# A change to a kernel

A Trainium2 kernel in Tile. Each change is traced through the code before it is run; then its result is given, and at the end why.

## The inputs

From the reference program:

~~~python
D_MODEL = 1024
BATCH = 1
SEQ = 512
DEPTH = 2
NORM_EPS = 1e-6
N_MOD = 6
Q_BLOCK = 128
NEG_INF = -1e30
SSD_HEADS = 16
SSD_HEAD_DIM = 64
SSD_INNER = SSD_HEADS * SSD_HEAD_DIM
SSD_STATE = 128
SSD_GROUPS = 2
SSD_CONV = 4
SSD_CONV_CH = SSD_INNER + 2 * SSD_GROUPS * SSD_STATE
SSD_CHUNK = 128
MLA_HEADS = 8
MLA_Q_RANK = 384
MLA_KV_RANK = 256
MLA_NOPE = 64
MLA_ROPE = 32
MLA_V = 64
ROPE_THETA = 10000.0
GLA_HEADS = 4
GLA_DK = 128
GLA_DV = 256
GLA_GATE_RANK = 16
GLA_GATE_NORM = 16.0
GLA_CHUNK = 64
NSA_HEADS = 8
NSA_GROUPS = 2
NSA_HEAD_DIM = 64
NSA_CMP_BLOCK = 32
NSA_CMP_STRIDE = 16
NSA_CMP_HIDDEN = 256
NSA_SEL_BLOCK = 64
NSA_N_SEL = 16
NSA_WINDOW = 512
NSA_FORCE = 1e4
FFN_HIDDEN = -(-8 * D_MODEL // (3 * 256)) * 256
L0_SIZES = (SSD_INNER, SSD_CONV_CH, SSD_HEADS, MLA_Q_RANK, MLA_KV_RANK, MLA_ROPE)
L0_IN = sum(L0_SIZES)
L0_CAT = SSD_INNER + MLA_HEADS * MLA_V
L1_IN = sum(L1_SIZES)
L1_CAT = GLA_HEADS * GLA_DV + NSA_HEADS * NSA_HEAD_DIM
DEPTH_2 = 1
def setup_inputs(seed=0):
    out = dict(first_inputs(seed))
    for name, value in second_inputs(seed + 1).items():
        if name != "x":
            out[name + "_2"] = value
    for name, value in third_inputs(seed + 2).items():
        if name != "x":
            out[name + "_3"] = value
    return out
def setup_inputs(seed=0):
    import zlib
    import numpy as np
    out = dict(_drawn_inputs(seed))
    spreads = {}
    factors = {'l0_q_a_norm_g': 3.103}
    for name, (base, spread) in spreads.items():
        noise = np.random.default_rng([zlib.crc32(name.encode()), seed]).standard_normal(out[name].shape)
        drawn = base * np.exp(spread * noise) if base else spread * noise
        out[name] = jnp.asarray(drawn.astype(out[name].dtype))
    for name, factor in factors.items():
        out[name] = (out[name] * factor).astype(out[name].dtype)
    return out
~~~

## The kernel

This version passes the check below. Parts that the changes do not touch are left out, as marked.

~~~python
import collections
from contextlib import ExitStack, contextmanager, nullcontext
import numpy as np
import concourse.bass as bass
import concourse.tile as tile
from concourse import mybir
from concourse._compat import with_exitstack
F32 = mybir.dt.float32
F32R = mybir.dt.float32r
I32 = mybir.dt.int32
U32 = mybir.dt.uint32
AF = mybir.ActivationFunctionType
# ... lines 13 to 20 left out
HALVES = (slice(0, T // 2), slice(T // 2, T))
# ... lines 22 to 37 left out
L0_SLOTS = dict(s4=18, xd=2, xdd=1, st=2)
# ... lines 39 to 42 left out
class Core:
    def __init__(self, ctx, tc, a, offs):
# ... lines 45 to 57 left out
        self.mark, self.st, self.pace = None, "a", None
    def load_consts(self, group, queue=None):
        self.consts(group, self.cpool.tile([128, self.a[group].shape[1]], F32, name=group), queue)
        if group == "vec":
            self.vec = self.groups.pop(group)
        else:
            self.ident = self.c("ident")
# ... lines 65 to 69 left out
    def consts(self, group, t=None, queue=None):
        if t is None:
            t = self.s4([128, self.a[group].shape[1]])
# ... lines 73 to 84 left out
    def nm(self, s):
        self.n += 1
        return f"{s}_{self.n}"
    @contextmanager
    def psum(self, **banks):
        with self.tc.tile_pool(name=self.nm("ps"), bufs=1, space=PSUM) as self.xpool:
# ... lines 91 to 98 left out
    def stream(self, st):
        was, self.st = self.st, st
        yield
        self.st = was
    def tmp(self, shape=(128, T), dt=F32):
        return self.spool.tile(list(shape), dt, tag="t" + self.st, name=self.nm("t" + self.st), bufs=self.tmps[self.st])
    def small(self, shape, tag="sm", bufs=8):
        tag += self.st
        return (self.spool if bufs == 1 else self.tpool).tile(list(shape), F32, tag=tag, name=self.nm(tag), bufs=bufs)
    def ps(self, shape=(128, T), st=None):
        st = st or self.st
        st = "a" if st == "d" else st
        return self.xpool.tile(list(shape), F32, tag="p" + st, name=self.nm("p" + st), bufs=self.banks[st])
    def pg(self):
        return self.pp.tile([128, T], F32, tag="pg", name=self.nm("pg"), bufs=2)
    def s4(self, shape=(128, 2, T), dt=F32, tag="s4"):
        return self.spool.tile(list(shape), dt, tag=tag, name=self.nm(tag), bufs=self.nslots[tag] if isinstance(self.nslots, dict) else self.nslots)
# ... lines 116 to 124 left out
    def h4(self, i, dt=F32):
        i %= 8
        t = self.hslots[i]
        if t is None or dt != F32R or t.dtype != F32R:
            self.hslots[i] = t = self.hpool.tile([128, 2, T], dt, tag=f"h{i}", name=self.nm("h"), bufs=1)
# ... lines 130 to 173 left out
    def wtiles(self, src, blocks):
        nc, n = self.nc, blocks * 128
        raw, hi, lo = (self.wpool.tile([128, 1024], dt, tag=t, name=self.nm(t), bufs=b)[:, :n] for t, dt, b in (("wraw", F32, WB[0]), ("whi", F32R, WB[1]), ("wlo", F32R, WB[1])))
        o = raw
        if len(src.shape) == 4:
            o, src = raw.rearrange("p (m k n) -> p m k n", m=src.shape[0], n=128), src.rearrange("m p k n -> p m k n")
        else:
            o = raw.rearrange("p (k n) -> p k n", k=src.shape[1])
# ... lines 182 to 185 left out
    def wload(self, w, m0, nm, k0, nk):
        out, per = [], max(1, 8 // nk)
        for m in range(0, nm, per):
            n = min(per, nm - m)
# ... lines 190 to 196 left out
        mm(ps, wh, xl, start=False, stop=False)
        self.mm_mark = mm(ps, wl, xh, start=False, stop=last)
        return i
    def gemm(self, w, x, evac, m0=0, nm=None, wide=False, tail=0):
        nm = w.shape[0] - m0 if nm is None else nm
        n = 0
        if wide:
            n = min(3 if getattr(x, "halved", False) else 4, nm)
            self.gemm_wide(w, x, evac, m0, n)
        for g in range(n, nm - tail, 2):
            self.gemm_group(w, x, evac, m0 + g, min(2, nm - tail - g))
        if tail:
            self.gemm_tail(w, x, evac, m0 + nm - tail, tail)
    def gemm_group(self, w, x, evac, m0, n):
        nk, at = w.shape[2], self.tc.cur_priority
        pss = [self.pg() for _ in range(n)]
# ... lines 213 to 220 left out
    def gemm_tail(self, w, x, evac, m0, n):
        nk = w.shape[2]
        ws = [self.wload(w, m0, n, k0, min(8, nk - k0)) for k0 in range(0, nk, 8)]
        hooks = {HOOK0: f for f in evac.chain}
        for half in HALVES:
            pss = [self.pg() if half.start == 0 or n == 1 else self.ps(st="a") for _ in range(n)]
# ... lines 227 to 239 left out
    def gemm_wide(self, w, x, evac, m0, n):
        nk = w.shape[2]
        pss = [self.pg() if i < 2 else self.ps(st="a") for i in range(n)]
        halves = HALVES if getattr(x, "halved", False) else [slice(0, T)]
# ... lines 244 to 268 left out
    def gemm_tok(self, w, x, evac, n0=0, n=None):
        nc = self.nc
        nk, at = w.shape[1], self.tc.cur_priority
        n = w.shape[2] if n is None else n
        pss = [self.pg() if j < 2 else self.ps(st="a") for j in range(4)]
# ... lines 274 to 291 left out
    def split(self, hi, lo, src, scale=None):
# ... lines 293 to 300 left out
    def sq_acc(self, acc, src, first, scale=1.0):
# ... lines 302 to 304 left out
        else:
            s = self.tmp()[:, : src.shape[-1]]
# ... lines 307 to 314 left out
    def pow_rstd(self, p, n, eps, pool=False):
        nc = self.nc
        w = p.shape[-1]
# ... lines 318 to 324 left out
        for _ in range(3):
# ... lines 326 to 335 left out
    def bcast_to(self, p, r, j0):
        for j in range(j0, j0 + r.shape[-1]):
            self.nc.tensor.matmul(p[:, j * 128 : j * 128 + 128], r[:, j - j0 : j - j0 + 1].to_broadcast([128, 128]), self.ident, start=True, stop=True)
# ... lines 339 to 349 left out
    def norm_h(self, r, x, gain, shift=None, update=None, h=None, half=slice(0, T)):
# ... lines 351 to 353 left out
        for k in range(KD):
# ... lines 355 to 365 left out
            else:
                self.mark = nc.scalar.activation(hi, t, AF.Identity, bias=shift(k))
                nc.vector.scalar_tensor_tensor(lo, t, shift(k), hi.bitcast(F32), ALU.add, ALU.subtract)
        return h
    def set_rows(self, h):
        if getattr(h, "rtok", None) is not None:
            h.rows = self.spool.tile([128, T], F32, name=self.nm("rows"))
# ... lines 373 to 394 left out
        evac, after = end()
# ... lines 396 to 400 left out
def _cols(w, idx):
    idx = np.asarray(idx)
    assert len(idx) % 128 == 0
    k = w.shape[0] // 128
# ... lines 405 to 408 left out
def _all(w):
    return _cols(w, np.arange(w.shape[1]))
def _tok(w):
    return _f(w.reshape(-1, 128, w.shape[1]).transpose(1, 0, 2))
def _pv(a):
    return a.reshape(-1, 128).T
def _rows(a, at, n=128):
    out = np.zeros((n, a.shape[1] if a.ndim > 1 else 1), a.dtype)
    out[at : at + a.shape[0]] = a.reshape(a.shape[0], -1)
    return out
def _taps(w):
    t, c = w.shape
# ... lines 421 to 432 left out
WEIGHTS = {
    "xT": lambda i: _f(i["x"][0].T.reshape(8, 128, 512).transpose(1, 0, 2)),
    "pos": lambda i: _f(i["positions"]),
# ... lines 436 to 564 left out
CST = {
    "ident": _grid(lambda p, u: p == u, 128),
    "ones": _grid(lambda p, u: p >= 0, 1),
    "rows": _grid(lambda p, u: u // 4 == u % 4, 16),
    "mhalf": _grid(lambda p, u: np.full(p.shape, -0.5), 1),
# ... lines 570 to 607 left out
def _offsets(parts):
    out, at = {}, 0
    for name, a in parts.items():
        out[name] = (at, a.shape[1])
        at += a.shape[1]
# ... lines 613 to 622 left out
class Layer0:
    def l0_rope(self, tab):
        nc = self.nc
        pi = self.tmp(dt=I32)
        nc.scalar.dma_start(pi, self.a["pos"].partition_broadcast(128))
# ... lines 628 to 642 left out
    def conv_evac(self, out, ps, w, taps, bias=None):
        nc = self.nc
        if bias is None:
            nc.scalar.activation(out, ps, AF.Copy, scale=w(taps - 1))
        else:
            nc.scalar.activation(out, ps, AF.Identity, scale=w(taps - 1), bias=bias)
        for s in range(1, taps):
            nc.vector.scalar_tensor_tensor(out[:, s:], ps[:, : T - s], w(taps - 1 - s), out[:, s:], ALU.mult, ALU.add)
    def silu_half(self, out, u):
        nc = self.nc
        t = self.tmp()[:, : u.shape[-1]]
        nc.scalar.activation(t, u, AF.Tanh)
        nc.vector.scalar_tensor_tensor(out, t, 1.0, u, ALU.add, ALU.mult)
    def softplus(self, out, x, shape):
        nc = self.nc
        e = self.tmp(shape)
        nc.scalar.activation(e, x, AF.Abs)
        nc.scalar.activation(e, e, AF.Exp, scale=-1.0)
        nc.scalar.activation(e, e, AF.Ln, bias=1.0)
        nc.vector.scalar_tensor_tensor(out, x, 0.0, e, ALU.max, ALU.add)
    def scan128(self, out, x):
        for t in (slice(c, c + 128) for c in range(0, T, 128)):
            self.nc.vector.tensor_tensor_scan(out[:, t], self.c("rst128")[: x.shape[0]], x[:, t], 0.0, ALU.mult, ALU.add)
    def attn_scores(self, q, k, w, bias, l, m=None):
        nc = self.nc
        s = self.ps()
        nc.tensor.matmul(s[:, :w], q, k, start=True, stop=True)
        p = self.tmp()
        m = self.small([128, 1], tag="m") if m is None else m
        nc.vector.tensor_tensor_reduce(p[:, :w], s[:, :w], bias, -1.0, 3e38, ALU.add, ALU.min, m)
        nc.scalar.activation(p[:, :w], p[:, :w], AF.Exp, bias=m, scale=-1.0, accum_out=l)
        return p
    def attn_pv(self, o, p, w, v, even=True):
        nc = self.nc
        nb = w // 128
        pt = self.ps()
        for b in range(nb):
            nc.tensor.transpose(pt[:, b * 128 : b * 128 + 128], p[:, b * 128 : b * 128 + 128], self.ident)
        st = self.tmp()
        if even:
            nc.scalar.activation(st[:, :w], pt[:, :w], AF.Copy)
        else:
            nc.vector.tensor_copy(st[:, :w], pt[:, :w])
        for b in range(nb):
            nc.tensor.matmul(o, st[:, b * 128 : b * 128 + 128], v(b), start=b == 0, stop=b == nb - 1)
    def pipeline(self, units, steps=1):
        live = []
        for u in [*units, *[None] * steps]:
            live = [g for g in [u, *live] if g is not None and next(g, live) is not live]
        assert not live
# ... lines 693 to 695 left out
    def l0_body(self, h, end):
# ... lines 697 to 707 left out
        def ev_a(m, ps):
# ... lines 709 to 721 left out
            else:
                nc.scalar.activation(dtr, ps[:16], AF.Identity, bias=self.v("l0_dtb")[:16])
# ... lines 724 to 775 left out
        ev, after = end()
# ... lines 777 to 780 left out
    def l0_attention(self, qh, kh, vt):
        nc = self.nc
        po, l = {}, {}
        def unit(i, hd):
            w, blk = 128 * (i + 1), slice(i * 128, i * 128 + 128)
            if hd == 0:
                po[i], l[i] = self.ps(), self.small([128, 8], tag="l")
            p = self.attn_scores(qh(hd)[:, blk], kh(hd)[:, :w], w, self.c("cmask")[:, T - w :], l[i][:, hd : hd + 1])
            yield
            self.attn_pv(po[i][:, hd * 64 : hd * 64 + 64], p, w, lambda b: vt(b)[:, hd * 64 : hd * 64 + 64], hd % 2)
            if hd == 7:
                li, o = l.pop(i), po.pop(i)
                nc.vector.tensor_scalar(li, li, 1e-30, None, ALU.max)
                nc.vector.reciprocal(li, li)
                ot = self.tmp()
                nc.vector.tensor_mul(ot.rearrange("p (h d) -> p h d", d=64), o.rearrange("p (h d) -> p h d", d=64), li.unsqueeze(2).to_broadcast([128, 8, 64]))
                self.attn_out(qh, ot, blk)
        self.pipeline(unit(i, hd) for i in range(4) for hd in range(8))
    def attn_out(self, out, ot, blk):
        nc = self.nc
        p = self.ps()
        for j in range(4):
            nc.tensor.transpose(p[:, j * 128 : j * 128 + 128], ot[:, j * 128 : j * 128 + 128], self.ident)
# ... lines 804 to 806 left out
    def l0_ssd(self, xbc, zs, misc, cs, fill):
# ... lines 808 to 811 left out
        nc.scalar.activation(al, self.v("l0_alog")[:16], AF.Exp)
        nc.vector.tensor_scalar(adt, dt, al, -1.0, ALU.mult, ALU.mult)
        self.scan128(cs, adt)
        pt = self.ps()
        for c in range(4):
            nc.tensor.transpose(pt[:, c * 16 : c * 16 + 16], dt[:, c * 128 : c * 128 + 128], self.ident[:16, :16])
            nc.tensor.transpose(pt[:, 64 + c * 16 : 80 + c * 16], cs[:, c * 128 : c * 128 + 128], self.ident[:16, :16])
        dc = misc[:, 64:192]
        nc.vector.tensor_copy(dc, pt[:, :128])
        dtT, csT = (dc[:, i * 64 : i * 64 + 64].rearrange("p (c h) -> p c h", h=16) for i in range(2))
        pl = self.ps()
        nc.tensor.matmul(pl[:, :64], self.ident[:, 127:128].to_broadcast([128, 128]), dc[:, 64:], start=True, stop=True)
        ecl, dec = misc[:, 192:256], misc[:, 256:320]
        nc.scalar.activation(ecl, pl[:, :64], AF.Exp)
        nc.vector.tensor_sub(dec, pl[:, :64], dc[:, 64:])
        nc.scalar.activation(dec, dec, AF.Exp)
# ... lines 828 to 831 left out
        def chunk(c):
            blk = slice(c * 128, c * 128 + 128)
# ... lines 834 to 836 left out
            for g in range(2):
                nc.tensor.matmul(p[:, g * 128 : g * 128 + 128], xbc(8 + g)[:, blk], xbc(10 + g)[:, blk], start=True, stop=True)
                if c < 3:
                    nc.tensor.transpose(p[:, 256 + g * 128 : 384 + g * 128], xbc(8 + g)[:, blk], self.ident)
# ... lines 841 to 843 left out
            for q in range(2):
                p = self.ps()
                for i in range(4):
                    self.pe_mark = nc.tensor.transpose(p[:, i * 128 : i * 128 + 128], xbc(q * 4 + i)[:, blk], self.ident)
# ... lines 848 to 851 left out
        def state(c):
            bg, xdd, new = bgs[c], xdds.pop(c), self.s4([128, 1024], tag="st")
# ... lines 854 to 856 left out
            for g in range(2):
                gs = slice(g * 512, g * 512 + 512)
# ... lines 859 to 864 left out
        def unit(c, b):
            blk, g = slice(c * 128, c * 128 + 128), b // 2
            if b == 0:
                fill(c)
                if c < 3:
                    state(c)
            if b == 2 and c < 3:
                chunk(c + 1)
            bc = self.ps()
            for i in range(4):
                hd = 4 * b + i
                nc.tensor.matmul(bc[:, i * 128 : i * 128 + 128], self.ident[:16, hd : hd + 1].to_broadcast([16, 128]), cs[:, blk], start=True, stop=True)
            e = self.tmp()
            nc.vector.tensor_sub(by4(e), by4(bc), csT[:, c, 4 * b : 4 * b + 4].unsqueeze(2).to_broadcast([128, 4, 128]))
            nc.vector.tensor_scalar(e, e, 0.0, None, ALU.min)
            nc.scalar.activation(e, e, AF.Exp)
            nc.vector.tensor_mul(by4(e), by4(e), bgs[c][:, g * 128 : g * 128 + 128].unsqueeze(1).to_broadcast([128, 4, 128]))
            if c:
                ce = self.tmp()
                nc.scalar.activation(ce, bc, AF.Exp)
                nc.gpsimd.tensor_tensor(by4(ce), by4(ce), xbc(10 + g)[:, blk].unsqueeze(1).to_broadcast([128, 4, 128]), op=ALU.mult)
            yield
            yp = self.pg()
            for i in range(4):
                hd = 4 * b + i
                o = yp[(i % 2) * 64 : (i % 2) * 64 + 64, (i // 2) * 128 : (i // 2) * 128 + 128]
                nc.tensor.matmul(o, xds[c][:, hd * 64 : hd * 64 + 64], e[:, i * 128 : i * 128 + 128], start=True, stop=c == 0)
                if c:
                    self.pe_mark = nc.tensor.matmul(o, sts[c - 1][:, hd * 64 : hd * 64 + 64], ce[:, i * 128 : i * 128 + 128], start=False, stop=True)
            for i in range(2):
                y = xbc(2 * b + i)[:, blk]
                nc.vector.scalar_tensor_tensor(y, y, self.v("l0_dskip", 2 * b + i), yp[:, i * 128 : i * 128 + 128], ALU.mult, ALU.add)
            if c == 3:
                nc.vector.tensor_tensor(xbc.pair(b), xbc.pair(b), zs.pair(b), op=ALU.mult)
        chunk(0)
        self.pipeline(unit(c, b) for c in range(4) for b in range(4))
class Layer1:
# ... lines 902 to 904 left out
    def l1_body(self, h, end):
# ... lines 906 to 911 left out
        nq, kv, gqk, gg, bs = self.fa(), self.fa(), self.fa(), self.fa(), self.fa()
# ... lines 913 to 932 left out
        self.gla_decays(bs, glr, gk2)
# ... lines 934 to 938 left out
        gv = [self.s4([128, 1024]) for _ in range(4)]
# ... lines 940 to 945 left out
        self.gla(bs, gqk, gv, gg)
# ... lines 947 to 952 left out
        ev, after = end()
# ... lines 954 to 973 left out
    def l1_compress(self, r, w1, hs):
        nc = self.nc
        pss = self.ps()
        for k0 in (0, 8):
            for m in range(2):
                raw = self.wpool.tile([128, 8, 128], F32, tag="wraw", name=self.nm("wc"), bufs=WB[0])
# ... lines 980 to 988 left out
    def nsa_prep(self, glr, wins):
# ... lines 990 to 993 left out
        hk, hv = (misc[:, 384 + 0 : 512].rearrange("p (m n) -> p m n", m=2) for _ in range(2))
        nc.vector.tensor_scalar(glr[32:56], glr[32:56], 0.5, 0.5, ALU.mult, ALU.add)
        p = self.ps()
        for i in range(4):
            nc.tensor.transpose(p[:, i * 24 : i * 24 + 24], glr[32:56, i * 128 : i * 128 + 128], self.ident[32:56, 32:56])
# ... lines 999 to 1015 left out
        for q in range(4):
            r = slice(q * 32, q * 32 + 32)
            nc.vector.tensor_copy(vc[r, :, q * 64 : q * 64 + 64], p[r, :128].rearrange("p (g d) -> p g d", d=64))
        yield gt, kc, vc
    def nsa(self, nq, kv, vt, gt, kc, vc):
        nc = self.nc
        cd = self.c("cdist").rearrange("p (i n) -> p i n", n=32)
        ots, pos, ls = self.fa(), {}, {}
        def compressed(i):
            blk = slice(i * 128, i * 128 + 128)
            ps = [self.ps(), self.ps()]
            for j in range(4):
                for g in range(2):
                    r = slice(g * 64, g * 64 + 64)
# ... lines 1030 to 1038 left out
            nc.scalar.activation(sc, sc, AF.Exp)
            yield
            nc.vector.tensor_reduce(l, sc, axis=AX.X, op=ALU.add)
            pt = self.ps()
            for g in range(2):
                nc.tensor.transpose(pt[:, g * 128 : g * 128 + 128], sc[:, g * 4 : g * 4 + 4].rearrange("p h n -> p (h n)"), self.ident)
            st = self.tmp()
            nc.vector.tensor_copy(st[:, :256], pt[:, :256])
            po = self.ps()
            for g in range(2):
                nc.tensor.matmul(po[:, g * 256 : g * 256 + 256], st[:, g * 128 : g * 128 + 128], vc[:, g], start=True, stop=True)
            self.nsa_gate(ots(i), po, l, gt[:, i], 0, None)
        def full(i, b, j):
            w, blk = 128 * (i + 1), slice(i * 128, i * 128 + 128)
            if j == 0:
                ls[i, b] = self.small([128, 8], tag="l")
            s, p = [self.ps() for _ in range(2)], [self.tmp() for _ in range(2)]
            m, ms = self.small([128, 2], tag="m"), self.small([128, 2], tag="m")
            for g in range(2):
                r = slice(g * 64, g * 64 + 64)
                nc.tensor.matmul(s[g][:, :w], nq(j)[r, blk], kv(2 + b)[r, :w], start=True, stop=True)
            for g in range(2):
                nc.vector.tensor_tensor_reduce(p[g][:, :w], s[g][:, :w], self.c("ndist")[:, T - w :], -1.0, 3e38, ALU.add, ALU.min, m[:, g : g + 1])
            nc.vector.tensor_mul(ms, m, self.c("slope")[:, j::4])
            for g in range(2):
                h = 4 * g + j
                nc.scalar.activation(p[g][:, :w], p[g][:, :w], AF.Exp, bias=ms[:, g : g + 1], scale=-(2.0 ** -(h + 1)), accum_out=ls[i, b][:, h : h + 1])
            yield
            if j == 0:
                pos[i, b] = self.ps()
            for g in range(2):
                h = 4 * g + j
                self.attn_pv(pos[i, b][:, h * 64 : h * 64 + 64], p[g], w, lambda kb: vt[:, kb, b * 128 + g * 64 : b * 128 + g * 64 + 64], g)
            if j == 3:
                self.nsa_gate(ots(i), pos.pop((i, b)), ls.pop((i, b)), gt[:, i], 1 + b, ots(i))
# ... lines 1074 to 1078 left out
        self.pipeline(units)
# ... lines 1080 to 1088 left out
    def gla_decays(self, bs, glr, gk2):
        nc, es = self.nc, []
        for hd in range(4):
# ... lines 1092 to 1094 left out
            nc.scalar.activation(bs(hd), p, AF.Identity, bias=self.v("l1_bgk", hd))
            nc.scalar.activation(e, bs(hd), AF.Abs)
            last = nc.scalar.activation(e, e, AF.Exp, scale=-1.0)
            es.append(e)
        with self.tc.issue_after(last.ins):
            for e in es:
                nc.scalar.activation(e, e, AF.Ln, bias=1.0)
        for hd, e in enumerate(es):
            nc.vector.scalar_tensor_tensor(e, bs(hd), 0.0, e, ALU.min, ALU.subtract)
            self.scan128(bs(hd), e)
    def gla(self, bs, gqk, gv, gg):
# ... lines 1106 to 1111 left out
        def level(hd, lev):
            b, q, k = bs(hd), gqk(hd), gqk(4 + hd)
# ... lines 1114 to 1116 left out
            if lev < 7:
# ... lines 1118 to 1124 left out
                nc.scalar.activation(f, f, AF.Exp, scale=-S)
                for x, s in ((k, slice(0, hs)), (q, slice(hs, 2 * hs))):
# ... lines 1127 to 1130 left out
            if lev == 7:
                for c in range(4):
                    nc.tensor.matmul(ch(pa, c), ch(k, c), ch(q, c), start=True, stop=True)
                nc.vector.tensor_mul(at, c4(pa), self.ident.unsqueeze(1).to_broadcast([128, 4, 128]))
# ... lines 1135 to 1140 left out
        def across(hd):
            b, q, k = bs(hd), gqk(hd), gqk(4 + hd)
# ... lines 1143 to 1145 left out
            nc.scalar.activation(qe, b, AF.Exp, scale=S)
# ... lines 1147 to 1150 left out
            nc.scalar.activation(kd, kd, AF.Exp, scale=-S)
# ... lines 1152 to 1154 left out
            for c in range(3):
                nc.tensor.transpose(ch(pk, c), ch(kd, c), self.ident)
            nc.scalar.activation(kt[:, :384], pk[:, :384], AF.Copy)
            st = self.h4(3 * hd + 2).rearrange("p a t -> p (a t)")[:, :768].rearrange("p (c v) -> p c v", c=3)
            for c in range(3):
                p = self.ps()
                nc.tensor.matmul(p[:, :256], ch(kt, c), gv[c][:, hd * 256 : hd * 256 + 256], start=True, stop=True)
                if c == 0:
                    nc.scalar.activation(st[:, 0], p[:, :256], AF.Copy)
                else:
                    nc.vector.scalar_tensor_tensor(st[:, c], st[:, c - 1], eb[:, c : c + 1], p[:, :256], ALU.mult, ALU.add)
            yield
            sq = []
            for v in range(2):
                o = self.ps()
                for c in range(4):
                    nc.tensor.matmul(ch(o, c), gv[c][:, hd * 256 + v * 128 : hd * 256 + v * 128 + 128], ch(at, c), start=True, stop=c == 0)
                    if c:
                        nc.tensor.matmul(ch(o, c), st[:, c - 1, v * 128 : v * 128 + 128], ch(qe, c), start=False, stop=True)
# ... lines 1174 to 1183 left out
        for hd in range(4):
            units += [level(hd, lev) for lev in (7, *range(7))] + [across(hd)]
        self.pipeline(units, 2)
class Block2:
# ... lines 1188 to 1191 left out
    def b2_values(self, h):
        nc = self.nc
        def ev(j, ps):
            t = self.tmp()
            nc.scalar.activation(t, ps, AF.Copy)
            nc.scalar.dma_start(self.vd[:, j * 128 : j * 128 + 128].rearrange("g t n -> t g n"), t.rearrange("p (g n) -> p g n", g=2))
        self.gemm_tok(self.a["b2_v"], self.tok(h), ev, 256, 512)
# ... lines 1199 to 1201 left out
    def b2_body(self, h, end):
# ... lines 1203 to 1234 left out
                self.split(sc.hi(j), sc.lo(j), c)
        sc, tmps = self.parts(), {}
        self.b2_attention(w, h, at)
        with self.stream("d"):
            for j in range(B2_J, 6):
                conv(j)
        self.gemm(w, h, ev_sc, 24, 18)
        mx, gates = self.fa(), {}
        def ev_g(i, ps):
            gates[i % 2] = t = self.tmp()
            nc.scalar.activation(t, ps, AF.Tanh, scale=0.5)
        def ev_b(b, m, first=False):
            def f(_, ps):
                t = gates[b]
                o = mx(m) if first else t
                nc.vector.scalar_tensor_tensor(o, t, 1.0, ps, ALU.add, ALU.mult)
                if not first:
                    nc.gpsimd.tensor_tensor(mx(m), mx(m), t, op=ALU.add)
            return f
        for m in range(KD):
            self.gemm(w, h, ev_g, 42 + 2 * m, 2)
            self.gemm(a["b2_attn"], at, ev_b(0, m, True), m, 1)
            self.gemm(a["b2_sc"], sc, ev_b(1, m), m, 1)
        cf = self.parts()
        self.b2_conf_norm(cc, cf)
        for m in range(0, KD, 2):
            self.gemm(w, h, ev_g, 58 + m, 2)
            self.gemm(a["b2_conf"], cf, lambda i, ps: ev_b(i % 2, i)(i, ps), m, 2)
        mh = self.parts()
        for m in range(KD):
            nc.scalar.activation(mh.hi(m), mx(m), AF.Copy, scale=0.5)
            nc.vector.scalar_tensor_tensor(mh.lo(m), mx(m), 0.5, mh.hi(m).bitcast(F32), ALU.mult, ALU.subtract)
        ev, after = end()
        self.gemm(a["b2_o"], mh, ev, wide=True)
        with self.stream("b"):
            return after()
    def b2_conv(self, out, x, j):
        nc = self.nc
        tap = lambda i: self.v("b2_cw", j * 31 + i)
        nc.scalar.activation(out, x, AF.Identity, scale=tap(30), bias=self.v("b2_cb", j))
        for s in range(1, 31):
            nc.vector.scalar_tensor_tensor(out[:, s:], x[:, : T - s], tap(30 - s), out[:, s:], ALU.mult, ALU.add)
    def b2_conf_norm(self, cc, cf):
        nc = self.nc
        m = self.small([128, 8], tag="rs")[:, :4]
        nc.vector.tensor_scalar(m, self.tok_sums([cc(j) for j in range(6)]), 1.0 / 768, None, ALU.mult)
        mu, acc = self.bcast_tok(m), self.tmp()
        for j in range(6):
            nc.vector.tensor_sub(cc(j), cc(j), mu)
            self.sq_acc(acc, cc(j), j == 0)
        r = self.rstd([acc], 768)
        hg = self.small([128, 12], tag="hg", bufs=1)
        nc.vector.tensor_scalar(hg[:, :6], self.v("b2_lg"), 0.5, None, ALU.mult)
        nc.vector.tensor_scalar(hg[:, 6:], self.v("b2_lb"), 0.5, None, ALU.mult)
        for j in range(6):
            u = cc(j)
            nc.vector.tensor_mul(u, u, r)
            nc.scalar.activation(u, u, AF.Identity, scale=hg[:, j : j + 1], bias=hg[:, 6 + j : 7 + j])
            self.silu_half(u, u)
            self.split(cf.hi(j), cf.lo(j), u)
    def b2_attention(self, w, h, at):
        nc, a = self.nc, self.a
        ml = self.small([128, 2, 3, 4, 4], tag="ml", bufs=1)
        nm, ls = ml[:, 0], ml[:, 1]
        ob, qs, ks, vs, bs, pos = [], [], [], [], [], {}
        def project(g):
            q, k, v, bias = self.s4(), self.s4(), self.s4([128, 4, 256]), self.s4([128, 4, 256])
            for l, t in ((qs, q), (ks, k), (vs, v), (bs, bias)):
                l.append(t)
            def ev(m, ps):
                i = (m - 12) % 4
                o = (q, k)[i // 2][:, i % 2]
                if g:
                    o, ps = o.rearrange("p (r l) -> p r l", r=4), ps.rearrange("p (l r) -> p r l", r=4)
                nc.scalar.activation(o, ps, AF.Copy, scale=1.0 if i // 2 else 0.125)
            self.gemm(w, h, ev, 12 + 4 * g, 4)
            if g:
                nc.sync.dma_start(v, self.vd[g - 1].rearrange("(l r) n -> l r n", r=4))
            else:
                self.gemm_tok(a["b2_v"], self.tok(h), lambda j, ps: nc.scalar.activation(v[:, j], ps, AF.Copy), 0, 256)
# ... lines 1315 to 1343 stand in the diff
        nc = self.nc
        ml = [self.s4() for _ in range(3)]
        mt, lt = [t[:4, 0] for t in ml], [t[:4, 1] for t in ml]
        for src, dst in ((nm, mt), (ls, lt)):
            for g in range(3):
                p = self.ps()
                for j in range(4):
                    nc.tensor.transpose(p[:4, j * 128 : j * 128 + 128], src[:, g, j], self.ident)
                o, i = dst[g], p[:4]
                if g:
                    o, i = o.rearrange("p (l r) -> p r l", r=4), i.rearrange("p (r l) -> p r l", r=4)
                nc.vector.tensor_copy(o, i)
        mm = self.tmp([4, T])
        nc.vector.tensor_tensor(mm, mt[0], mt[1], op=ALU.min)
        nc.vector.tensor_tensor(mm, mm, mt[2], op=ALU.min)
        for g in range(3):
            nc.vector.tensor_sub(mt[g], mm, mt[g])
            nc.scalar.activation(mt[g], mt[g], AF.Exp)
            nc.vector.tensor_mul(lt[g], lt[g], mt[g])
        nc.vector.tensor_add(mm, lt[0], lt[1])
        nc.vector.tensor_add(mm, mm, lt[2])
        nc.vector.reciprocal(mm, mm)
        p = self.ps()
        for g in range(3):
            nc.vector.tensor_mul(mt[g], mt[g], mm)
            for j in range(4):
                i = g * 16 + j * 4
                nc.tensor.transpose(p[:, i : i + 4], self.b2_sub(mt[g], g, j), self.ident[:4, :4])
        cf = self.small([128, 48], tag="cf", bufs=1)
        nc.vector.tensor_copy(cf, p[:, :48])
        for g in range(3):
            o = ob[g].rearrange("p j (h d) -> p (j h) d", d=64)
            nc.vector.tensor_mul(o, o, cf[:, g * 16 : g * 16 + 16].unsqueeze(2).to_broadcast([128, 16, 64]))
        for f in range(2):
            p = self.ps()
            for g in range(3):
                for j in range(4):
                    nc.tensor.matmul(self.b2_sub(p, g, j), ob[g][:, j, f * 128 : f * 128 + 128], self.ident, start=g + j == 0, stop=g == 2, skip_group_check=True)
            self.split(at.hi(f), at.lo(f), p)
class Block3:
    def shift_evac(self, out, ps, i):
        nc = self.nc
        nc.scalar.activation(out, ps, AF.Copy, scale=self.omu[:, i : i + 1])
        nc.vector.scalar_tensor_tensor(out[:, 1:], ps[:, : T - 1], self.v("b3_mu", i), out[:, 1:], ALU.mult, ALU.add)
    def head_tok(self, src):
        nc = self.nc
        p = self.ps()
        for j in range(4):
            nc.tensor.matmul(p[:, 2 * j : 2 * j + 2], src[:, j * 128 : j * 128 + 128], self.c("hsel"), start=True, stop=True)
        return p[:, :8]
    def head_rstd(self, src, n, eps):
        return self.head_bcast(self.pow_rstd(self.head_tok(src), n, eps))
    def head_bcast(self, r):
        nc = self.nc
        e = self.tmp()
        nc.vector.tensor_copy(e.rearrange("p (a b) -> p a b", b=64), r.unsqueeze(2).to_broadcast([128, 8, 64]))
        p = self.ps()
        for j in range(4):
            sl = slice(j * 128, j * 128 + 128)
            nc.tensor.matmul(p[:, sl], e[:, sl], self.ident, start=True, stop=True)
        return p
    def slots(self, tile, x):
        v = tile.rearrange("p (d e) s t -> p e d s t", e=2)
        return [v[:, e, :, x(e)] for e in range(2)]
    def halves(self, ap):
        v = ap.rearrange("p (d e t) -> p e d t", e=2, t=64)
        return [v[:, e] for e in range(2)]
    def b3_mixer(self, h, end):
        with self.phase("b3", *B3_RES):
            return self.b3_body(h, end)
    def b3_body(self, h, end):
        nc, a = self.nc, self.a
        self.set_rows(h)
        w = a["b3_in"]
        for g in ("cst3", "cst3b"):
            n = a[g].shape[1]
            self.consts(g, self.spool.tile([128, -(-n // 128) * 128], F32, name=g)[:, :n])
        sm = self.small([128, 128], tag="b3", bufs=1)
        self.omu, oka, hw, half = sm[:, :14], sm[:, 14:18], sm[:, 18:66], sm[:, 66:78]
        nc.vector.tensor_scalar(self.omu, self.v("b3_mu"), -1.0, 1.0, ALU.mult, ALU.add)
# ... lines 1424 to 1432 left out
        def ev_s(m, ps):
            if m == 0:
                nc.gpsimd.memset(ab, 0.0)
                nc.scalar.activation(ab[:4], ps[:4], AF.Identity, bias=self.v("b3_dtb")[:4])
# ... lines 1437 to 1449 left out
        ry, gq = self.fa(), [self.fa() for _ in range(3)]
# ... lines 1451 to 1502 left out
        ev, after = end()
# ... lines 1504 to 1506 left out
    def rwkv_in(self, w, h, j):
        x = self.fa(tag="s" + self.st)
# ... lines 1509 to 1513 left out
    def rwkv(self, x, j, lora, lt, gs, half, oka, ry):
        nc = self.nc
        kappa = float(np.exp(-0.5))
        H = [slice(0, 64), slice(64, 128)]
        st = "s" + self.st
        E = self.spool.tile([128, 8, 3, 64], F32, tag="rE", name=self.nm("rE"), bufs=2)
        pl, rk = self.small([128, 8], tag="pl", bufs=1), self.small([128, 8], tag="rk", bufs=1)
        r, k, v, s, al, kk, cs, e = (x(i) for i in range(8))
        cols = slice(128 * j, 128 * j + 128)
        p = self.ps()
        nc.tensor.matmul(p, lora[:64, 0, cols], lt[:64], start=True, stop=True)
        nc.scalar.activation(s, p, AF.Tanh, scale=0.5, bias=half[:, j : j + 1])
        nc.scalar.activation(s, s, AF.Identity, scale=0.5, bias=0.5)
        p = self.ps()
        nc.tensor.matmul(p, lora[64:, 0, cols], lt[64:], start=True, stop=True)
        nc.scalar.activation(al, p, AF.Tanh, scale=0.5, bias=half[:, 4 + j : 5 + j])
        sq = self.tmp()
        nc.scalar.activation(kk, k, AF.Copy, scale=self.v("b3_kk", j))
        nc.scalar.activation(sq, kk, AF.Square)
        nc.vector.tensor_mul(kk, kk, self.head_rstd(sq, 1, 1e-6))
        for c in range(8):
            t = slice(64 * c, 64 * c + 64)
            nc.vector.tensor_tensor_scan(cs[:, t], self.c("rst64"), s[:, t], 0.0, ALU.mult, ALU.add)
        nc.vector.tensor_sub(s, cs, s)
        nc.scalar.activation(s, s, AF.Exp, scale=-kappa)
        for o, y, z in zip(self.slots(E, lambda e: 1), self.halves(kk), self.halves(s)):
            nc.vector.tensor_mul(o, y, z)
        nc.scalar.activation(e, cs, AF.Exp, scale=-kappa)
# ... lines 1542 to 1544 left out
        nc.scalar.activation(e, cs, AF.Exp, scale=kappa)
        nc.vector.scalar_tensor_tensor(kk, al, 1.0, kk, ALU.add, ALU.mult)
        BK = self.s4([128, 8, 2, 64], tag=st)
        for o, y, z in zip(self.slots(BK, lambda e: e), self.halves(kk), self.halves(e)):
            nc.vector.scalar_tensor_tensor(o, y, -0.5, z, ALU.mult, ALU.mult)
        nc.scalar.activation(al, al, AF.Identity, scale=half[:, 8 + j : 9 + j], bias=oka[:, j : j + 1])
# ... lines 1551 to 1557 left out
        MM = [self.s4([128, 8, 128], tag=st) for _ in range(2)]
        for b in range(2):
            p = [self.ps() for _ in range(2)]
# ... lines 1561 to 1567 left out
        G, Z = (self.s4([128, 8, 128], tag=st) for _ in range(2))
        for dst, src in ((Z, lambda c: E[:, c, 1 - c % 2 : 3 - c % 2]), (G, lambda c: BK[:, c])):
            for b in range(2):
                p = self.ps()
                for q in range(4):
                    nc.tensor.transpose(p[:, q * 128 : q * 128 + 128], src(4 * b + q).rearrange("p s t -> p (s t)"), self.ident)
                nc.scalar.activation(dst[:, 4 * b : 4 * b + 4].rearrange("p c t -> p (c t)"), p, AF.Copy)
        sysc, outc = [slice(64, 128), slice(0, 64)], [slice(0, 64), slice(64, 128)]
        AB = lambda hp, c: MM[hp][H[c % 2], c, sysc[c % 2]]
        AK = lambda hp, c: MM[hp][H[1 - c % 2], c, sysc[c % 2]]
        XX = self.s4([128, 2, 8, 64], tag=st)
# ... lines 1579 to 1583 left out
        q32 = [slice(0, 32), slice(64, 96)]
# ... lines 1585 to 1608 left out
        for c in range(8):
# ... lines 1610 to 1613 left out
            else:
                nc.scalar.activation(Sl, S, AF.Copy, scale=pl[:, c : c + 1])
                pu = [self.ps() for _ in range(2)]
# ... lines 1617 to 1641 left out
        nc.scalar.activation(y, y, AF.Identity, scale=self.v("b3_lw", j), bias=self.v("b3_lb", j))
# ... lines 1643 to 1652 left out
    def invert(self, X, XT, LT, both):
        nc = self.nc
        H = [slice(0, 64), slice(64, 128)]
# ... lines 1656 to 1678 left out
        a, b = ([slice(64 * e + 32 * i, 64 * e + 32 * i + 32) for e in range(2)] for i in range(2))
        A, B = slice(0, 32), slice(32, 64)
# ... lines 1681 to 1706 left out
    def gdn_decays(self, ab):
# ... lines 1708 to 1711 left out
        nc.scalar.activation(al, self.v("b3_alog")[:4], AF.Exp)
# ... lines 1713 to 1715 left out
        for c in range(4):
            nc.tensor.transpose(p[:, c * 36 : c * 36 + 36], ab[:36, c * 128 : c * 128 + 128], self.ident[:36, :36])
# ... lines 1718 to 1721 left out
        nc.tensor.matmul(p[:, :144], self.ident[:, 127:128].to_broadcast([128, 128]), gb.rearrange("p c h -> p (c h)"), start=True, stop=True)
        gl = p[:, :144].rearrange("p (c h) -> p c h", h=36)[:, :, :4]
        sc = self.small([128, 4, 4, 4], tag="gsc", bufs=1)
        egl, kds, egc, nb = (sc[:, i] for i in range(4))
        nc.scalar.activation(egl, gl, AF.Exp)
        nc.vector.tensor_sub(kds, gl, gcT)
        nc.scalar.activation(kds, kds, AF.Exp)
        nc.scalar.activation(egc, gcT, AF.Exp)
        nc.vector.tensor_scalar(nb, beta, -1.0, None, ALU.mult)
        return gcT, beta, egl, kds, egc, nb
    def gdn(self, heads, gq, dec, ab, gz):
        nc = self.nc
        gcT, beta, egl, kds, egc, nb = dec
        H = [slice(0, 64), slice(64, 128)]
        by = lambda x: x.rearrange("p (c t) -> p c t", t=128)
        ch = lambda x, c: x[:, c * 128 : c * 128 + 128]
        tag = "s" + self.st
        LT, AT, XF = (self.fa(tag=tag) for _ in range(3))
# ... lines 1740 to 1742 left out
        for i, hd in enumerate(heads):
# ... lines 1744 to 1752 left out
            nc.tensor.matmul(pb, self.ident[:4, hd : hd + 1].to_broadcast([4, 128]), ab[:4], start=True, stop=True)
# ... lines 1754 to 1756 left out
            nc.scalar.activation(e, e, AF.Exp)
            nc.scalar.activation(eq, pb, AF.Exp)
# ... lines 1759 to 1763 left out
            for c in range(4):
                nc.vector.scalar_tensor_tensor(ch(LT(i), c), ch(p, c), nb[:, c, hd : hd + 1], ch(es, c), ALU.mult, ALU.mult)
# ... lines 1766 to 1770 left out
            for x, o in ((k, kt(i)), (v, vt(i))):
                p = self.ps()
                for c in range(4):
                    nc.tensor.transpose(ch(p, c), ch(x, c), self.ident)
# ... lines 1775 to 1780 left out
        q32 = [slice(0, 32), slice(64, 96)]
        self.invert(X, XT, lambda e, s, a=False: LT(s // 4).rearrange("p (c t) -> p c t", t=128)[q32[e] if a else H[e], s % 4, H[e]], True)
        pw, pxt, W = self.ps()[H[1]], self.ps()[H[0]], self.tmp()[H[1]]
        for s in range(8):
            sl = slice(s * 64, s * 64 + 64)
            nc.tensor.matmul(pw[:, sl], cut(LT(s // 4), 0, 1)[:, s % 4], X[H[0], s], start=True, stop=True)
        nc.scalar.activation(W, pw, AF.Copy)
        for s in range(8):
            sl = slice(s * 64, s * 64 + 64)
# ... lines 1790 to 1795 left out
        for i, hd in enumerate(heads):
# ... lines 1797 to 1809 left out
        for c in range(4):
            po = self.ps()
            for i, hd in enumerate(heads):
                u, o = ch(U(i), c), ch(po, i)
                if c:
                    p = self.ps()
                    nc.tensor.matmul(p[:, :128], ch(WK(i), c), S[:, i], start=True, stop=True)
                    nc.vector.scalar_tensor_tensor(u, p[:, :128], nb[:, c, hd : hd + 1], u, ALU.mult, ALU.add)
# ... lines 1818 to 1828 left out
        for hd in heads:
# ... lines 1830 to 1834 left out
class Net(Core, Layer0, Layer1, Block2, Block3):
    def ada_unit(self, layer, m):
        nc = self.nc
        for i in (m, m + 1):
            w = self.apool.tile([128, D], F32, tag="wa", name=self.nm("wa"), bufs=1)
# ... lines 1840 to 1842 left out
    def ada_sum(self, layer, i, w, pool=False):
        nc = self.nc
        o, b = self.mod[:, layer * 48 + i : layer * 48 + i + 1], self.v(f"l{layer}_adab", i)
        if pool:
            nc.gpsimd.tensor_tensor(w, w, self.scb, op=ALU.mult)
            nc.scalar.activation(w, w, AF.Copy, accum_out=o)
            nc.scalar.activation(o, o, AF.Identity, bias=b)
# ... lines 1850 to 1904 left out
    def end_gated(self, layer, gate, which, norm, tail, own=True):
        def end():
# ... lines 1907 to 1913 left out
            e = self.tpool.tile([128, 16], F32, tag="e", name=self.nm("e"), bufs=1)
# ... lines 1915 to 1927 left out
            def ev(m, ps, half=slice(0, T)):
# ... lines 1929 to 1946 left out
                if m == KD - 2 and tail == 1:
                    ev.chain = [lambda: others(slice(0, T))]
            def add(t, q, w=None, cols=slice(0, T)):
# ... lines 1950 to 1954 left out
            def last(ps, half, js):
# ... lines 1956 to 1975 left out
                def norm_y():
                    for i, c in enumerate(js):
                        nc.tensor.transpose(q[:, :, c], r[0][:, i * 128 : i * 128 + 128], self.ident[:4, :4])
# ... lines 1979 to 2061 left out
    def end_last(self, out):
        nc = self.nc
        x, acc, sums = self.x_load(), [], {}
        def ev(m, ps, half=slice(0, T)):
# ... lines 2066 to 2104 left out
    def out_sums(self, acc, key, m, src, scale=1.0):
# ... lines 2106 to 2153 left out
def kernel(**inputs):
# ... lines 2155 to 2160 left out
    for name, v in arrays.items():
        args[name] = nc.dram_tensor(f"in_{name}_dram", v.shape, mybir.dt.from_np(v.dtype), kind="ExternalInput").ap()
# ... lines 2163 to 2168 left out
~~~

## The check

Each version is built for the chip and then run in the instruction-level simulator with its race detector on. The run must end, and the outputs must be finite and agree with the reference within bounds. A version can fail by a data race, a semaphore race, a deadlock, NaN or inf, wrong values, a read of memory that it has not written, or a refusal by the build. The simulator fills memory that was never written with NaN and refuses most reads of bytes that still belong to an earlier tile. Tile gives a tile its slot at its first write; tiles of one tag take their slots in the order in which the code first writes them, while other ready work may be reordered; a deadlock over slots is found when the kernel is built. The race detector takes semaphore waits and drains, with what follows from them, as order. Queue order serves between TensorE's matmuls and transposes, except in the row-tile case below; on another engine it does not order a compute instruction's write after an earlier compute instruction's read, whatever the distance. It also counts as data races, when nothing orders them, two engines on one PSUM bank and 32-partition quadrant, reads included; two matmuls from different row tiles of one tiling mode into one bank and quadrant; and two Pool instructions in which different Q7 cores both read or both write the same 16 partitions, the cores being counted from each operand's start partition. A wait on an engine's compute instruction covers its earlier compute instructions. Most reads of SBUF or PSUM bytes last written under another tensor's name are refused, padding included.

## Change 1, to the kernel above

~~~diff
--- before.py
+++ after.py
@@ -1315,29 +1315,43 @@
             wd = 256 if g == 0 else 128
             for hd in range(4):
                 nc.vector.tensor_scalar(bias[:, hd, :wd], self.c(f"d{g}"), -float(2.0 ** (-8.0 * (4 * g + hd + 1) / 12)), None, ALU.mult)
-        def unit(g, j, hd):
-            r = slice(hd % 2 * 64, hd % 2 * 64 + 64)
-            q, k, v = qs[g][r, hd // 2], ks[g][r, hd // 2], vs[g]
-            if g == 0:
-                vb = max(j - 1, 0)
-                k, bias = k[:, vb * 128 : (j + 1) * 128], bs[g][:, hd, 256 - 128 * (j + 1 - vb) : 256]
-            else:
-                vb, k, bias = j, k[:, j * 128 : j * 128 + 128], bs[g][:, hd, :128]
-            wd = bias.shape[-1]
-            p = self.attn_scores(q[:, j * 128 : j * 128 + 128], k, wd, bias, ls[:, g, j, hd : hd + 1], m=nm[:, g, j, hd : hd + 1])
+        def unit(g, j, t):
+            q, k, v = qs[g][:, t, j * 128 : j * 128 + 128], ks[g][:, t], vs[g]
+            vb = max(j - 1, 0) if g == 0 else j
+            k, wd = k[:, vb * 128 : (j + 1) * 128], (j + 1 - vb) * 128
+            o = 256 - wd if g == 0 else 0
+            s, p = [self.ps() for _ in range(2)], self.tmp()
+            for e in range(2):
+                r = slice(e * 64, e * 64 + 64)
+                nc.tensor.matmul(s[e][:, :wd], q[r], k[r], start=True, stop=True)
+            for e in range(2):
+                hd = 2 * t + e
+                m, pe = nm[:, g, j, hd : hd + 1], p[:, e * wd : e * wd + wd]
+                nc.vector.tensor_tensor_reduce(pe, s[e][:, :wd], bs[g][:, hd, o : o + wd], -1.0, 3e38, ALU.add, ALU.min, m)
+                nc.scalar.activation(pe, pe, AF.Exp, bias=m, scale=-1.0, accum_out=ls[:, g, j, hd : hd + 1])
             yield
-            if hd == 0:
+            if t == 0:
                 pos[g, j] = self.ps()
                 if j == 0:
                     ob.append(self.s4([128, 4, 256]))
-            self.attn_pv(pos[g, j][:, hd * 64 : hd * 64 + 64], p, wd, lambda b: v[:, vb + b, hd * 64 : hd * 64 + 64])
-            if hd == 3:
+            nb = wd // 128
+            pt, st = self.ps(), self.tmp()
+            for b in range(2 * nb):
+                nc.tensor.transpose(pt[:, b * 128 : b * 128 + 128], p[:, b * 128 : b * 128 + 128], self.ident)
+            if t:
+                nc.scalar.activation(st[:, : 2 * wd], pt[:, : 2 * wd], AF.Copy)
+            else:
+                nc.vector.tensor_copy(st[:, : 2 * wd], pt[:, : 2 * wd])
+            for e in range(2):
+                hd = 2 * t + e
+                for b in range(nb):
+                    nc.tensor.matmul(pos[g, j][:, hd * 64 : hd * 64 + 64], st[:, (e * nb + b) * 128 : (e * nb + b) * 128 + 128], v[:, vb + b, hd * 64 : hd * 64 + 64], start=b == 0, stop=b == nb - 1)
+            if t:
                 nc.scalar.activation(ob[g][:, j], pos.pop((g, j))[:, :256], AF.Copy)
-        self.b2_values(h)
         for g in range(3):
             project(g)
             with self.stream("b"):
-                self.pipeline(unit(g, j, hd) for j in range(4) for hd in range(4))
+                self.pipeline(unit(g, j, t) for j in range(4) for t in range(2))
         with self.stream("b"):
             self.b2_merge(ob, nm, ls, at)
     def b2_merge(self, ob, nm, ls, at):
~~~

### Trace

1. The diff, hunk by hunk.
- `unit(g, j, t)` replaces `unit(g, j, hd)`: two heads per unit, `hd = 2*t + e`; `vb`, `wd` and the bias offset `o` are recomputed.
- Scores are inlined: two PSUM tiles `s` (tag `pb`), one `p` (tag `tb`), writes to `nm` and `ls`.
- After `yield`: `pos[g, j]` opens at `t == 0`; `pt` (tag `pb`) and `st` (tag `tb`) hold both heads; the copy runs on ScalarE or VectorE by `t`; PV matmuls go into `pos`; `ob[g][:, j]` is evacuated at `t == 1`.
- `self.b2_values(h)` is deleted.
- The pipeline runs 8 units per group in place of 16.

2. The deleted call. Who writes `self.vd`, and before which read? The printed writer is in `b2_values`: `nc.scalar.dma_start(self.vd[:, j * 128 : j * 128 + 128].rearrange("g t n -> t g n"), ...)`, fed by `gemm_tok(self.a["b2_v"], self.tok(h), ev, 256, 512)`. Four token chunks of 512 columns fill two groups of [512, 256]. The reader is in `project(g)`: `if g: nc.sync.dma_start(v, self.vd[g - 1].rearrange("(l r) n -> l r n", r=4))`.

3. The loop `for g in range(3)` by hand. For g = 0, `project` fills `v[:, j]` from `gemm_tok(..., 0, 256)` and never touches `vd`. For g = 1 it loads `vd[0]`, 512 × 256 × 4 = 524,288 bytes. For g = 2 it loads `vd[1]`. The diff adds no new call of `b2_values`, and the printed part of `b2_body` goes from `b2_attention(w, h, at)` to `conv`, `gemm` and the gates without one. Lines 1199 to 1234 are left out in part, and the allocation of `vd` is not printed. On the printed lines, the only call that wrote `vd` is gone and both reads remain: the g = 1 load reads DRAM that nothing has written.

4. Where that load leads. `vs[1]` receives the bytes. They become the moving operand `v[:, vb + b, hd * 64 : hd * 64 + 64]` with `vb = j`, `b = 0`, and flow through `pos[1, j]` into `ob[1][:, j]`. In `b2_merge`, `ob[g]` is scaled by `cf` and summed over all g into `p` by matmuls with `self.ident`. NaN times any value is NaN, so `at.hi(f)` and `at.lo(f)` are NaN. `gemm(a["b2_attn"], at, ...)` spreads this to `mx`, `mh` and the block's output. The fault does not depend on the schedule.

5. Waits that go with the deletion. The removed block held four stores to `vd`, and the loads waited on them as read after write. With no store left, no second access to `vd` exists among the printed lines, so the loads race with nothing. The removed `gemm_tok` also took two `pg` tiles, two `pa` tiles and four `td` tiles; dropping them only lowers slot demand.

6. Indices for g = 0. At j = 0: `vb = 0`, `wd = 128`, `o = 128`, bias columns 128:256; the old form `256 - 128*(0+1-0)` also gives 128. At j = 2: `vb = 1`, keys 128:384, `wd = 256`, `o = 0`. At j = 3: `vb = 2`, keys 256:512. For g > 0: `vb = j`, `wd = 128`, bias 0:128, which is the range written by `bias[:, hd, :wd]`. Head mapping: old `r = hd % 2`, slot `hd // 2`; new `e` and `t` with `hd = 2t + e`. Operands match head for head.

7. Widths. `p`, `pt` and `st` are [128, 512]. The largest use is `2*wd = 512`, exactly one 2 KiB fp32 bank for `pt`. With `nb = 2`, transposes b = 0..3 cover `p` columns 0:512, all written as `pe` for e = 0 (0:256) and e = 1 (256:512). With `nb = 1`, columns 0:256 are written and read. The PV operand `(e*nb + b)*128` picks block 0,1 for e = 0 and 2,3 for e = 1, matching that layout. No read falls outside written columns.

8. Row tiles. `q[r]` and `k[r]` start at partition 0 for e = 0 and at 64 for e = 1, so the two score matmuls come from different row tiles. Could they hit one bank? `s = [self.ps() for _ in range(2)]` gives each its own tile, padded to a bank, and both are live together. The Trainium skill, PSUM — Partial Sum Buffer, forbids different row tiles on one bank at once; the two tiles keep them apart. Reuse of a slot by a later unit follows the VectorE read of the earlier tile.

9. Accumulation in `pos`. Head 0 runs `start=True` at b = 0 and accumulates at b = 1; head 1 then starts. The same skill page states that a start clears the written-bits of the bank, not the data, and that matmuls complete in program order. Head 0's group is finished before head 1's start, and columns 0:64 are never written again, so its sum survives. The ScalarE read of `pos[:, :256]` at `t == 1` follows all four heads' writes by Tile's dependency.

10. Engines and operands. `nc.vector.tensor_copy(st, pt)` has one PSUM input and an fp32 SBUF output, which is legal. `tensor_tensor_reduce` has one PSUM input, `s[e]`. Its neighbours: VectorE writes `pe` for e = 1 while ScalarE rewrites `pe` for e = 0, on disjoint SBUF columns, and `m` is a tracked operand from VectorE to ScalarE. Each `pt` is read by one engine only. `nm` and `ls` get all 3 × 4 × 4 entries.

11. PSUM slots, tag `pb`. `pipeline` runs the new unit's first half, then the older unit's second half. First-write order: `s0, s1` (u0); `s0, s1` (u1); `pt` (u0); `pos` (j = 0); `s0, s1` (u2); `pt` (u1); and so on. Each `s` frees after its reduce, which needs only `p`. Each `pt` frees after its copy. `pos` is held across `s0, s1` of the next unit and one `pt`, each of which frees without `pos`. Two slots therefore suffice, as `pos` plus one did before the change. With two slots the `s` pair is serialised behind a VectorE read, which is still ordered. The bank count is left out.

12. SBUF slots, tag `tb`. Order: `p`(u0), `p`(u1), `st`(u0), `p`(u2), `st`(u1). `p`(u0) frees after its transposes, before `st`(u0) is needed; `st` frees after its PV matmuls. The pattern per unit is one `p` and one `st`, of unchanged size, so neither demand nor space grows.

13. Weighing. The paired unit closes on indices, banks, bits and slots. The one fault is certain on every schedule: `vd` is read at g = 1 with no printed writer. It could surface as a refused read at the load or as NaN further on. `vd` is DRAM that no earlier tile is shown to own, and never-written memory is filled with NaN, so a plain DMA is more likely to copy the fill than be refused. The forecast is NaN entering the PV matmuls of group 1 and reaching the output, with a refused read of unwritten memory as the second possibility.

Verdict before the run: it produces NaN or inf (chance of passing: 6 in 100).

### Result

The version produced NaN or inf.

~~~text
NonfiniteError: vd_82 has 131072 nan elements, 100%
~~~

## Trying a fix

Step 3 found this: `vd_82` is the DRAM tensor behind `self.vd`, and its 131072 NaN elements are the 512 × 256 of `vd[0]`, read for g = 1. A repair must write both groups before that load; restoring `self.b2_values(h)` ahead of the loop does.

~~~diff
--- before.py
+++ after.py
@@ -1349,4 +1349,5 @@
             if t:
                 nc.scalar.activation(ob[g][:, j], pos.pop((g, j))[:, :256], AF.Copy)
+        self.b2_values(h)
         for g in range(3):
             project(g)
~~~

The four stores of `b2_values` again cover columns 0:512 of the token chunks for both groups, and the loads wait for them. The call stands outside the `b` stream, as before the change, so its slots are the proven ones. What remains is the paired unit, which the run had not reached: its order of `pb` and `tb` first writes could deadlock over left-out slot counts. Two of each suffice by the code, so a pass is likely. Chance of passing: 88 in 100.

The patched version passed the check.

The run confirms that the restored call supplies the missing data and that the paired unit passes with it; the patched version was not run on a chip. It cures the fault and keeps the pairing, giving up only the deletion of the call.

"Read for g = 1" is an inference: the message fits `vd[1]` as well. "Must write both groups before that load" is too strong: `vd[1]` is needed only by the g = 2 load.

"Which the run had not reached" is not shown, and the build had already found no slot deadlock in the paired unit without the call.

## Why change 1 failed

The rule: a scratch tensor must be written before it is read. That comes from the code; the NaN comes from the simulator's fill of memory never written. Before the change, the four stores of `b2_values` came first in program order and Tile made both loads wait for them.

A chip would be harmed too (not run): the code shows groups 1 and 2 multiplying by whatever bytes `vd` held.

The trace in hindsight. Steps 2 and 3 decided it, and they hold.

Step 13 placed the stop too late: "NaN entering the PV matmuls of group 1 and reaching the output". The NaN was reported at `vd` itself, so step 4's path onward was never needed. Step 5's "no second access to `vd` exists" is false as written: step 3 names two loads. Both only read, so its conclusion that they race with nothing holds.

The result settles that the left-out lines hold no earlier writer of the elements read, and that the read shows as NaN rather than as a refusal. Step 3 rested on left-out lines, steps 11 and 12 on unprinted slot counts. The patched version keeps the paired unit and passes, so the conclusions of steps 6 to 12 that it is sound agree with the check.

To carry over. When a rewrite removes a line, list what that line writes and find another writer that comes before each remaining read. `self.b2_values(h)` was called only for what it writes, and nothing used a returned value, so its loss leaves no missing name behind.
